# A change to a kernel

A Trainium2 kernel in raw Bass. Each change is traced through the code before it is run; then its result is given, and at the end why.

## The inputs

From the reference program:

~~~python
D_MODEL = 1024
BATCH = 1
SEQ = 256
DEPTH = 2
HEAD_DIM = 64
N_Q_HEADS = 8
N_KV_HEADS = 2
GQA_GROUP = N_Q_HEADS // N_KV_HEADS
ATTN_WIDTH = N_Q_HEADS * HEAD_DIM
KV_WIDTH = N_KV_HEADS * HEAD_DIM
QKV_COLS = ATTN_WIDTH + 2 * KV_WIDTH
CONV_WIDTH = D_MODEL - ATTN_WIDTH
IN_COLS = QKV_COLS + 3 * CONV_WIDTH
D_FF = 2752
BLOCK = 128
WINDOW = 128
N_BUCKETS = 32
MAX_DISTANCE = 128
GRID_W = 64
ROPE_THETA = 10000.0
SHORT_K = 3
HYENA_EMB = 33
HYENA_FILTER_WIDTH = 64
HYENA_MIN_DECAY = math.log(1e-2) / 0.3
HYENA_MAX_DECAY = math.log(1e-2) / 1.5
EPS = 1e-6
NEG_INF = -1e30
N_EVEN = (DEPTH + 1) // 2
N_ODD = DEPTH // 2
N_HEADS = D_MODEL // HEAD_DIM
A_HEADS = N_HEADS // 2
A_BRANCHES = ((128, 1), (512, 4), (2048, 16))
B_HEADS = N_HEADS - A_HEADS
B_Q_RANK = D_MODEL // 4
IDX_HEADS = 8
IDX_DIM = 32
TOPK_MAX = 256
C_HEADS = N_HEADS
C_KV_HEADS = C_HEADS // 8
C_WINDOW = 128
D_FF_2 = 2816
NUM_BUCKETS = 32
MAX_DISTANCE_2 = 2048
N_EVEN_2 = (DEPTH + 1) // 2
def setup_inputs(seed=0):
    out = dict(first_inputs(seed))
    for name, value in second_inputs(seed + 1).items():
        if name != "x":
            out[name + "_2"] = value
    return out
def setup_inputs(seed=0):
    import zlib
    import numpy as np
    out = dict(_drawn_inputs(seed))
    spreads = {}
    factors = {'rel_table': 2.869,
     'a_qk_g': 8.0,
     'a_sink': 8.0,
     'b_conv_b': 5.644,
     'c_qk_g': 8.0,
     'd_conv_b': 3.372,
     'd_f_b1': 3.349,
     'd_f_b2': 3.477,
     'd_f_b3': 3.146,
     'd_f_freq': 4.665,
     'final_g_2': 2.867,
     'hyb_cq_g_2': 4.24,
     'swa_sinks_2': 4.274}
    for name, (base, spread) in spreads.items():
        noise = np.random.default_rng([zlib.crc32(name.encode()), seed]).standard_normal(out[name].shape)
        drawn = base * np.exp(spread * noise) if base else spread * noise
        out[name] = __import__('jax').numpy.asarray(drawn.astype(out[name].dtype))
    for name, factor in factors.items():
        out[name] = (out[name] * factor).astype(out[name].dtype)
    return out
~~~

## The kernel

This version passes the check below. Parts that the changes do not touch are left out, as marked.

~~~python
import math
from contextlib import ExitStack
import numpy as np
import concourse.bass as bass
from concourse import mybir
F32 = mybir.dt.float32
BF16 = mybir.dt.bfloat16
ALU = mybir.AluOpType
ACT = mybir.ActivationFunctionType
AX = mybir.AxisListType
P = 128
D = 1024
KD = D // P
S = 256
# ... lines 15 to 19 left out
NEG = -1e30
# ... lines 21 to 28 left out
LAG = 2
# ... lines 30 to 36 left out
PAR = dict(bmod=144, ng1=48, ng2=48, fg=8, aqg=2, cqg=2, bcw=12, bcb=4, dcw=36, dcb=12, skip=4,
# ... lines 38 to 42 left out
HOT = 2048
# ... lines 44 to 49 left out
PAR_AT, PAR_W = offsets(PAR)
CST_AT, CST_W = offsets(CST)
CST0_AT, CST0_W = offsets(CST0)
STAGES = [("ffn", 66), ("ab", 26), ("ffn", 66), ("ffn", 66), ("cd", 26), ("ffn", 66),
          ("ffn", 66), ("hy", 33), ("ffn", 66), ("ffn", 66), ("sw", 18), ("ffn", 66)]
FIRST = []
# ... lines 56 to 65 left out
        f, after = FIRST[i], FIRST[i] + -(-blocks // 3)
# ... lines 67 to 78 left out
ENTRY, STEPS, OWN, LEAVE = split_groups()
# ... lines 80 to 93 left out
def spread(first, last, slots, less=0):
# ... lines 95 to 99 left out
RAW = (2, 3, 5)
# ... lines 101 to 141 left out
PAIRS = {
# ... lines 143 to 161 left out
def build(nc, stream, wmod, par, cst, cst0, xT, crow, out):
    scratch = nc.dram_tensor("bias_rows", (4, 16, 512), F32)
    with ExitStack() as ctx:
        def sb(name, shape, dt=F32):
            return ctx.enter_context(nc.sbuf_tensor(name, shape, dt))
        def sem(name):
            return ctx.enter_context(nc.semaphore(name))
# ... lines 169 to 175 left out
        ones = sb("ones", [P, P])
        x = sb("x", [P, KD, S])
        sq = sb("sq", [P, KD, S])
# ... lines 179 to 186 left out
        biasT = sb("biasT", [P, 16, 384])
        par_s = sb("par_s", [P, PAR_W])
        cst_s = sb("cst_s", [P, CST_W])
        modT = sb("modT", [P, NMOD, KD])
        ada = sb("ada", [P, 3, KD])
        rs = sb("rs", [P, S])
# ... lines 193 to 208 left out
        widx = sb("widx", [P, TT, 8])
        no_sink = sb("no_sink", [P, 1])
        mskb = sb("mskb", [P, TT, S], BF16)
# ... lines 212 to 217 stand in the diff
            if (g, k) >= (6, 4) and g < 8 and k % MODR < 2:
                return biasT[:].rearrange("p h c -> p (h c)")[:, 4096 + k % MODR * D:4096 + (k % MODR + 1) * D]
            return modw[:, k % MODR, :]
# ... lines 221 to 229 left out
        rope_c, rope_s = proj[:, 6:11, :], proj[:, 11:16, :]
        y_tmp = proj[:, 6:10, :].rearrange("p (b c) s -> p b (c s)", b=2)
        def backwards(c):
# ... lines 233 to 239 stand in the diff
        neg_sink = sb("neg_sink", [P, 24])
        raw_both = proj[:, 8:17, :].rearrange("p c s -> p (c s)")[:, 0:KD * (S + 2)].bitcast(BF16).rearrange("p (b k s) -> p b k s", b=2, s=S + 2)
        raw_hi, raw_lo, raw_shift = raw_both[:, 0, :, 0:S], raw_both[:, 1, :, 0:S], raw_both[:, :, :, S]
# ... lines 243 to 246 left out
        f_rows = wide[0:16, HOT:2 * HOT].rearrange("h (s j) -> h s j", s=4)
# ... lines 248 to 263 left out
        acc = ctx.enter_context(nc.psum_tensor("acc", [P, 4 * 512], F32))
        pwv = ctx.enter_context(nc.psum_tensor("pw", [P, (LAG + 1) * 512], F32))
        pw = [pwv[:, i * 512:(i + 1) * 512] for i in range(LAG + 1)]
# ... lines 267 to 270 left out
        def pa(name, i=0, w=1, rows=P):
            o, _ = PAR_AT[name]
            return par_s[0:rows, o + i:o + i + w]
# ... lines 274 to 284 left out
        inv_bank = (acc[:, 1536:1536 + S], pw[0][:, 0:S], pw[1][:, 0:S], pw[2][:, 0:S])
# ... lines 286 to 293 left out
        sums_set = sem("sums_set")
        spectrum_ready = sem("spectrum_ready")
        decay_in = sem("decay_in")
# ... lines 297 to 302 stand in the diff
        scaled, sum_ready, rsT_mm, rsT_ready = sem("scaled"), sem("sum_ready"), sem("rsT_mm"), sem("rsT_ready")
        sq_ready, ssq_ready = sem("sq_ready"), sem("ssq_ready")
        affine_ready, h_hi_ready, h_ready = sem("affine_ready"), sem("h_hi_ready"), sem("h_ready")
        gu_ready, silu_done, gated_ready = sem("gu_ready"), sem("silu_done"), sem("gated_ready")
        a_hi_ready, act_ready = sem("a_hi_ready"), sem("act_ready")
        x_updated, acc_done = sem("x_updated"), sem("acc_done")
        proj_mm, proj_evac = sem("proj_mm"), sem("proj_evac")
# ... lines 310 to 326 left out
        out_saved = sem("out_saved")
# ... lines 328 to 341 left out
        NSTAGE = len(STAGES)
        kinds = [kind for kind, _ in STAGES]
        evac_no = {i: n - (12 if i > kinds.index("cd") else 0) - (8 if i > kinds.index("hy") else 0) for i, n in proj_no.items()}
        STAGE_OF = {kind: i for i, (kind, _) in enumerate(STAGES)}
        AFTER = [FIRST[i] + -(-blocks // 3) for i, (_, blocks) in enumerate(STAGES)]
        ROOT = {}
        for i, (kind, _) in enumerate(STAGES):
            ROOT["norm", i] = len(ROOT) + 1
            if kind == "cd":
                ROOT["filter"] = len(ROOT) + 1
            if kind in ("ab", "cd", "hy"):
                ROOT[kind] = len(ROOT) + 1
# ... lines 354 to 360 stand in the diff
            return (pw[0][:], pw[1][:])[HY_BANKED.index(n) % 2]
        def pair_bank(kind, g):
            return 1024 if kind == "cd" else 1024 + g % 2 * 512
# ... lines 364 to 369 left out
        def _(sp):
            sp.dma_start(condb[:], bass.AP(crow.tensor, 0, [[0, P], [1, D]])).then_inc(cond_in, 16)
            def load_mod(g, k):
                held = 2 * MODR if g * KD + k < 2 * KD + MODR else MODR
                if g * KD + k >= held:
                    sp.wait_ge(mod_used, g * KD + k - held + 1)
                sp.dma_start(mod_slot(g, k), wmod[g, k]).then_inc(mod_load[k if g < 2 else k % MODR], 16)
            def load_pair(t):
                if t >= NT:
                    return
                if t >= LAND:
                    sp.wait_ge(lo_ready, PAIR_SPLIT[t - LAND])
                w = D if half(t) else 2 * D
                sp.dma_start(land[:, t % LAND].rearrange("p b n -> p (b n)")[:, 0:w], stream[t, :, 0:w]).then_inc(land_load[t % LAND], 16)
            def load_down(t):
# ... lines 385 to 387 left out
                if n >= LAND:
                    sp.wait_ge(lo_ready, SPLIT_NO[DOWN_TRIPLES[n - LAND], 2])
                sp.dma_start(land_d[:, n % LAND], stream[t, :, 2 * D:3 * D]).then_inc(down_load[n % LAND], 16)
# ... lines 391 to 393 left out
            sp.dma_start(x[:], xT).then_inc(x_in, 16)
            sp.dma_start(par_s[:, 0:PAR_FIRST], par[:, 0:PAR_FIRST]).then_inc(par_in, 16)
# ... lines 396 to 404 left out
            for i, (kind, blocks) in enumerate(STAGES):
                for n, t in enumerate(range(FIRST[i], AFTER[i])):
                    if n == 1 and i in MOD_AT and i and STAGES[i - 1][0] != "ffn":
                        sp.wait_ge(triple_used, FIRST[i])
                    for what, which in LOADS[i, n]:
                        if what == "mod":
                            load_mod(*which)
                        elif what == "pair":
                            load_pair(which)
                        else:
# ... lines 415 to 436 stand in the diff
            pool.wait_ge(rows_saved, 64)
            for sets, before in (([(0, 0, 8)], None), ([(1, 0, 8), (2, 8, 8)], "cd"), ([(3, 0, 16)], "hy")):
                if before == "cd":
                    pool.wait_ge(conv_done, 8)
                elif before == "hy":
                    pool.wait_ge(pair_b, pair_no[STAGE_OF["hy"]] + 8)
                for which, at, count in sets:
                    pool.dma_start(biasT[:, at:at + count, :],
# ... lines 445 to 448 left out
        def _(pe):
            mm = nc.tensor.matmul
            def await_triple(t, blocks=3):
                pe.wait_ge(lo_ready, SPLIT_NO[t, blocks - 1])
            def product(o, lhs, rhs, start, stop):
                mm(o, lhs[0], rhs[0], start=start, stop=False, skip_group_check=True)
                mm(o, lhs[0], rhs[1], start=False, stop=False, skip_group_check=True)
                return mm(o, lhs[1], rhs[0], start=False, stop=stop, skip_group_check=True)
            def weights(t, b, i, j, n=P):
                return [r[:, t % RING, b, i * n + j.start:i * n + j.stop] for r in (ring_hi, ring_lo)]
# ... lines 459 to 468 stand in the diff
                    pe.wait_ge(filt_act, l)
                else:
                    pe.wait_ge(decay_in, 16)
                    pe.wait_ge(root_ready, ROOT["norm", 2])
                mm(pssq[0:64, 0:S], pa(("fw1", "fw2", "fw3")[l], 0, 64, 64 if l else 33), fh(l - 1) if l else c0("zT", rows=33),
                   start=True, stop=True).then_inc(filt_mm, 1)
            def filter_tap(n):
# ... lines 476 to 478 left out
                mm(pssq[:], fh(2)[:, (n % 2) * P:(n % 2 + 1) * P], pa("fw4", (n // 2) * 512, 512, 64),
                   start=True, stop=True).then_inc(filt_mm, 1)
            def filter_spectrum():
                pe.wait_ge(sums_set, 2)
                mm(pw[2][:], ones[:], f_sq[:, 3, :], start=True, stop=True).then_inc(filt_mm, 1)
# ... lines 484 to 489 stand in the diff
                                   cs("CS"[c], tt * 256 + jt * P, P), src[:, tt, :], start=(tt == 0), stop=(tt == TT - 1))
                return m
            def sumsq_of_sum(n):
                pe.wait_ge(sum_ready, SUM_NO[n])
                mm(pssq[:, 0:S], ones[:], sq[:, 0, :], start=True, stop=True).then_inc(ssq_ready, 1)
            def turn_root(n):
                pe.wait_ge(root_ready, ROOT["norm", n])
                for tt in range(TT):
                    m = mm(pssq[:, tt:tt + 1], rs[0:1, tt * P:(tt + 1) * P], ones[0:1, 0:1], start=(tt == 0), stop=True,
# ... lines 499 to 505 stand in the diff
            def ffn(i):
                f0, t0 = ffn_no[i] * NFF, FIRST[i]
                def up(j):
                    await_triple(t0 + j, 1)
                    if f0 + j > LAG:
                        pe.wait_ge(act_ready, f0 + j - LAG)
                    if i in RAW and j in (LAG + 1, LAG + 2):
                        pe.wait_ge(raw_scaled, 2 * RAW.index(i) + 2)
                        pe.wait_ge(bias_out, 2 * RAW.index(i) + 2)
                    for b in range(1 if half(t0 + j) else 2):
                        if b:
                            if j == 1 and deferred(i):
                                sumsq_of_sum(i)
                            await_triple(t0 + j, 2)
                        for k in range(KD):
                            if i == 0 and j == UNSHIFTED and b == 0:
                                pe.wait_ge(h_ready, k + 1)
# ... lines 523 to 525 left out
                def up_first(j=0):
                    for k in range(KD):
                        pe.wait_ge(h_ready, KD * i + k + 1)
                        for b in range(2):
                            if k == 0:
                                await_triple(t0 + j, b + 1)
# ... lines 532 to 534 left out
                def up_raw(j):
                    pe.wait_ge(shift_ready, RAW.index(i) + 1)
                    for k in range(KD):
                        pe.wait_ge(raw_ready, KD * RAW.index(i) + k + 1)
                        if (j, k) == ((1, 1) if STAGES[i - 1][0] == "ab" else (0, KD - 1)):
                            sumsq_of_sum(i)
                        for b in range(2):
                            if k == 0:
                                await_triple(t0 + j, b + 1)
# ... lines 544 to 546 left out
                def up_plain(j):
                    for b in range(2):
                        await_triple(t0 + j, b + 1)
# ... lines 550 to 555 left out
                def shift0_products(j):
                    pe.wait_ge(shift0_ready, 1)
                    for b in range(2):
                        await_triple(t0 + j, b + 1)
# ... lines 560 to 564 left out
                def down(j, k):
                    if k == 0:
                        pe.wait_ge(act_ready, f0 + j + 1)
                        await_triple(t0 + j, 3)
# ... lines 569 to 612 left out
            def await_evac(n):
                if n in HY_VALUES:
                    pe.wait_ge(val_evac, HY_VALUES.index(n) + 1)
                else:
                    pe.wait_ge(proj_evac, evac_no[STAGE_OF["hy"]] + HY_OTHERS.index(n) + 1)
            def await_chunk(c):
                await_evac(CHUNKS["hy"].index(c))
            def chunk(i, kind, n):
                t, b = FIRST[i] + n // 3, n % 3
                bank = bank_of(kind, n)
                await_triple(t, b + 1)
# ... lines 624 to 709 left out
            def out_products(i, j, ks, first=0, last=KD - 1):
                n = STAGES[i][1] - KD + j
                t, b = FIRST[i] + n // 3, n % 3
                await_triple(t, b + 1)
# ... lines 714 to 727 left out
            def merge_rest(i, kind):
                g = pair_no[i] + len(PAIRS[kind])
                seen_ks = [k for ks in PART[kind].values() for k in ks]
                last = PAIRS[kind][-1][-1]
# ... lines 732 to 744 left out
                out_products(i, 2, low[0:1], -1, last).then_inc(acc_done, 1)
# ... lines 746 to 748 left out
                out_products(i, 3, low, -1, last).then_inc(acc_done, 1)
# ... lines 750 to 752 left out
                out_products(i, 5, high, -1, last).then_inc(triple_used if ab else acc_done, 1)
# ... lines 754 to 757 left out
                out_products(i, 7, high, -1, last).then_inc(triple_used, 1)
            def mixer_sw(i):
# ... lines 760 to 764 left out
                for p in range(10):
# ... lines 766 to 777 left out
                    out_part(i, "sw", p)
                    if p >= 2:
                        pair_values(i, "sw", p - 2)
# ... lines 781 to 788 stand in the diff
                    chunk(i, "ab", n)
                pe.wait_ge(qk_ready, 1)
                pe.wait_ge(bias_in, 16)
# ... lines 792 to 828 left out
            def z_spectrum(jt):
# ... lines 830 to 832 left out
                else:
                    pe.wait_ge(pair_e, pair_no[STAGE_OF["cd"]] + 4)
# ... lines 835 to 841 left out
            def inverse(jt, cts):
                pe.wait_ge(y_ready, jt + 1)
# ... lines 844 to 849 left out
            def merge_cd(i):
                lead = STAGES[i][1] - KD
                def out(j, ks):
                    n = lead + j
                    t, b = FIRST[i] + n // 3, n % 3
                    await_triple(t, b + 1)
# ... lines 856 to 867 left out
                for j in range(3):
                    out(j, range(4, KD))
                for j in range(3, KD):
# ... lines 871 to 877 stand in the diff
                for n in range(6, 11):
                    chunk(i, "cd", n)
                pe.wait_ge(qk_ready, 2)
# ... lines 881 to 913 left out
            def indexer(i):
                t, b = FIRST[i] + 7 // 3, 7 % 3
                await_triple(t, b + 1)
# ... lines 917 to 927 left out
            def queries_b(i):
                t, b = FIRST[i] + 8 // 3, 8 % 3
                await_triple(t, b + 1)
# ... lines 931 to 990 left out
                    if p < 9:
                        pair_turn(i, "hy", p - 1)
                merge_rest(i, "hy")
# ... lines 994 to 1000 stand in the diff
                    continue
                if kind == "ab":
                    pe.wait_ge(cst_in, 16)
# ... lines 1004 to 1015 left out
        def _(act):
            fn = nc.scalar.activation
# ... lines 1018 to 1020 left out
            fn(condb[:], condb[:], ACT.Silu).then_inc(cond_done, 1)
            def bias_rows():
                act.wait_ge(rest_in, 16)
                for which, n in enumerate((8, 8, 8, 16)):
                    act.wait_ge(filt_mm, which + 1)
                    fn(f_rows[0:n, which, :], acc[0:n, which * 512:(which + 1) * 512], ACT.Copy, scale=8.0).then_inc(rows_ready, 1)
            def filter_layer(l):
                act.wait_ge(filt_dve, l + 1)
                fn(fh(l), ft(0), ACT.Sin).then_inc(filt_act, 1)
            def filter_squares():
                act.wait_ge(sums_set, 1)
                fn(f_sq, f_sq, ACT.Square).then_inc(filt_act, 1)
            def inverse_root(what, dst, src, scale):
                fn(dst, src, ACT.Ln, scale=scale, bias=eps_col[:, 0:1]).then_inc(ln_done, 1)
                act.wait_ge(ln_done, ROOT[what])
                fn(dst, dst, ACT.Exp, scale=-0.5).then_inc(root_ready, 1)
            def root_of(n):
                act.wait_ge(ssq_ready, n + 1)
                inverse_root(("norm", n), rs[:], pssq[:, 0:S], 1.0 / D)
            def root_table():
# ... lines 1041 to 1050 stand in the diff
                for k in range(KD):
                    act.wait_ge(x_updated, KD * (n - 1) + k + 1)
                    fn(h_hi[:, k, :], x[:, k, :], ACT.Copy, scale=pa("ng2", (n - 6) * KD + k)).then_inc(h_hi_ready, 1)
                    if k % 2:
                        for q in (k - 1, k):
                            fn(sq[:, q, :], x[:, q, :], ACT.Square).then_inc(sq_ready, 1)
                split_high(ENTRY[n])
                if kind == "ffn":
                    split_high(STEPS[n, 0])
                if kind == "hy":
                    split_high(OWN[n][0:3])
# ... lines 1062 to 1064 left out
            def norm_raw(n):
                root_table()
                for k in range(KD):
                    act.wait_ge(x_updated, KD * (n - 1) + k + 1)
                    fn(raw_hi[:, k, :], x[:, k, :], ACT.Copy, scale=ada[:, 0, k:k + 1]).then_inc(raw_hi_ready, 1)
                    if k % 2:
                        for q in (k - 1, k):
                            fn(sq[:, q, :], x[:, q, :], ACT.Square).then_inc(sq_ready, 1)
# ... lines 1073 to 1075 left out
                for k in range(KD):
                    act.wait_ge(affine_ready, KD * n + k + 1)
                    fn(h_hi[:, k, :], h[:, k, :], ACT.Identity, bias=modT[:, 3 * n, k:k + 1]).then_inc(h_hi_ready, 1)
            def norm_plain():
                for k in range(KD):
                    act.wait_ge(affine_ready, k + 1)
                    fn(raw_hi[:, k, :], h[:, k, :], ACT.Copy).then_inc(plain_hi_ready, 1)
# ... lines 1083 to 1085 left out
            def hidden_plain(ks):
                for k in ks:
                    fn(h_hi[:, k, :], h[:, k, :], ACT.Identity, bias=modT[:, 1, k:k + 1]).then_inc(h_hi_ready, 1)
            def norm(n):
                if deferred(n):
                    norm_deferred(n)
                    return
                if n in RAW:
                    norm_raw(n)
                    return
# ... lines 1096 to 1115 stand in the diff
                for t, b in group:
                    if t >= NT:
                        continue
                    assert SPLITS[high[0]] == (t, b), (SPLITS[high[0]], t, b)
                    high[0] += 1
                    if b < 2:
                        act.wait_ge(land_load[t % LAND], 16 * (t // LAND + 1))
                    else:
                        act.wait_ge(down_load[DOWN_NO[t] % LAND], 16 * (DOWN_NO[t] // LAND + 1))
                    if t >= RING:
                        old = max(i for i in range(NSTAGE) if FIRST[i] <= t - RING)
                        if kinds[old] == "ffn" and b < 2:
                            act.wait_ge(gu_ready, ffn_no[old] * NFF + t - RING - FIRST[old] + 1)
                        else:
                            act.wait_ge(triple_used, t - RING + 1)
                    fn(ring_hi[:, t % RING, b, :], land[:, t % LAND, b, :] if b < 2 else land_d[:, DOWN_NO[t] % LAND, :],
                       ACT.Copy).then_inc(hi_ready, 1)
            def own_high(i, t, blocks=range(3)):
                split_high([(t, b) for b in blocks if (t, b) in OWN[i]])
            def silu(f, j):
                r = unit_rows(FIRST[i] + j)
                if i == 0 and j < UNSHIFTED:
                    act.wait_ge(gu_ready, j + 1)
                    act.wait_ge(bias0_out, min(j, 1) + 1)
                    fn(sig[:, j % 2, :], pw[j][:, 0:S], ACT.Silu, bias=bias0[:, 2 * j:2 * j + 1]).then_inc(silu_done, 1)
                elif i in RAW and j < 2:
                    act.wait_ge(raw_scaled, 2 * RAW.index(i) + j + 1)
                    act.wait_ge(bias_out, 2 * RAW.index(i) + j + 1)
                    fn(sig[:, j % 2, :], sig[:, j % 2, :], ACT.Silu, bias=bsb[:, 2 * j:2 * j + 1]).then_inc(silu_done, 1)
                elif deferred(i):
                    act.wait_ge(scaled, (f - 4) * NFF + j + 1)
                    fn(sig[:, j % 2, :], sig[:, j % 2, :], ACT.Silu).then_inc(silu_done, 1)
                else:
                    act.wait_ge(gu_ready, f * NFF + j + 1)
                    fn(sig[0:r, j % 2, :], pw[j % (LAG + 1)][0:r, 0:S], ACT.Silu).then_inc(silu_done, 1)
                act.wait_ge(gated_ready, f * NFF + j + 1)
                fn(a_hi[0:r, j % (LAG + 1), :], act_in[0:r, j % 2, :], ACT.Copy).then_inc(a_hi_ready, 1)
# ... lines 1153 to 1188 left out
            def pair_out(i, kind, p):
# ... lines 1190 to 1192 left out
                fn(o_hi[:, oc, :], acc[:, o:o + S], ACT.Copy).then_inc(pair_oh, 1)
# ... lines 1194 to 1208 left out
            def mixer_ab(i):
                t = FIRST[i] + 2
                def evac(n):
                    act.wait_ge(proj_mm, proj_no[i] + n + 1)
                    fn(proj[:, CHUNKS["ab"][n], :], pw[n % 2][:, 0:S], ACT.Copy).then_inc(proj_evac, 1)
# ... lines 1214 to 1412 left out
        def _(dve):
            v = nc.vector
            steps = [0]
            def done(ins):
                steps[0] += 1
                ins.then_inc(dve_step, 1)
                dve.wait_ge(dve_step, steps[0])
            def sinks():
                dve.wait_ge(rest_in, 16)
# ... lines 1422 to 1433 left out
            def filter_sums():
# ... lines 1435 to 1437 left out
                v.tensor_tensor(f_dif, f_taps[:, 1], f_taps[:, 0], ALU.subtract).then_inc(sums_set, 1)
            def filter_squares():
                dve.wait_ge(filt_act, 4)
                done(v.tensor_tensor(f_sq[:, 0:2, :], f_sq[:, 0:2, :], f_sq[:, 2:4, :], ALU.add))
                v.tensor_tensor(f_sq[:, 3, :], f_sq[:, 0, :], f_sq[:, 1, :], ALU.add).then_inc(sums_set, 1)
# ... lines 1443 to 1449 left out
            def mod_block(g, k):
# ... lines 1451 to 1458 left out
                if k == KD - 1:
                    o = PAR_AT["bmod"][0]
                    dve.wait_ge(mod_used, g * KD + KD)
                    v.tensor_tensor(modT[:, g, :], macc[:, g % 2, :], par_s[:, o + g * KD:o + (g + 1) * KD],
                                    ALU.add).then_inc(mod_done, 1)
# ... lines 1464 to 1469 left out
            def low_half(n, k):
                dve.wait_ge(h_hi_ready, KD * n + k + 1)
                v.scalar_tensor_tensor(h_lo[:, k, :], x[:, k, :], pa("ng2", (n - 6) * KD + k), h_hi[:, k, :],
                                       ALU.mult, ALU.subtract).then_inc(h_ready, 1)
            def norm_deferred(n):
                kind = STAGES[n][0]
                dve.wait_ge(sq_ready, KD * n + KD)
                done(v.tensor_tensor(sq[:, 0:4, :], sq[:, 0:4, :], sq[:, 4:8, :], ALU.add))
                done(v.tensor_tensor(sq[:, 0:2, :], sq[:, 0:2, :], sq[:, 2:4, :], ALU.add))
                v.tensor_tensor(sq[:, 0, :], sq[:, 0, :], sq[:, 1, :], ALU.add).then_inc(sum_ready, 1)
# ... lines 1480 to 1485 left out
            def raw_low(n, k):
                dve.wait_ge(raw_hi_ready, KD * RAW.index(n) + k + 1)
                v.scalar_tensor_tensor(raw_lo[:, k, :], x[:, k, :], ada[:, 0, k:k + 1], raw_hi[:, k, :],
                                       ALU.mult, ALU.subtract).then_inc(raw_ready, 1)
            def raw_out(n, j):
                dve.wait_ge(gu_ready, ffn_no[n] * NFF + j + 1)
                v.tensor_tensor(gu[:, j], raw_bank(n, j)[:, :, 0:S],
                                rs[:].unsqueeze(1).to_broadcast([P, 2, S]), ALU.mult).then_inc(raw_scaled, 1)
                v.tensor_copy(bsb[:, 2 * j:2 * j + 2], raw_bank(n, j)[:, :, S]).then_inc(bias_out, 1)
            def norm_raw(n):
                dve.wait_ge(sq_ready, KD * n + KD)
                done(v.tensor_tensor(sq[:, 0:4, :], sq[:, 0:4, :], sq[:, 4:8, :], ALU.add))
                done(v.tensor_tensor(sq[:, 0:2, :], sq[:, 0:2, :], sq[:, 2:4, :], ALU.add))
                v.tensor_tensor(sq[:, 0, :], sq[:, 0, :], sq[:, 1, :], ALU.add).then_inc(sum_ready, 1)
# ... lines 1500 to 1503 left out
            def scale_shift(n):
# ... lines 1505 to 1507 left out
                v.tensor_tensor(raw_shift[:, 1, :], modT[:, 3 * n, :], raw_shift[:, 0, :], ALU.subtract).then_inc(shift_ready, 1)
            def norm_plain():
# ... lines 1510 to 1512 left out
                for k in range(KD + 2):
                    if k < KD:
                        v.scalar_tensor_tensor(h[:, k, :], x[:, k, :], ada[:, 0, k:k + 1], rs[:], ALU.mult, ALU.mult).then_inc(affine_ready, 1)
                    if k >= 2:
                        dve.wait_ge(plain_hi_ready, k - 1)
                        v.tensor_tensor(raw_lo[:, k - 2, :], h[:, k - 2, :], raw_hi[:, k - 2, :], ALU.subtract).then_inc(plain_ready, 1)
# ... lines 1519 to 1526 left out
                v.tensor_tensor(shift0[:, 1, :], modT[:, 1, :], shift0[:, 0, :], ALU.subtract).then_inc(shift0_ready, 1)
            def hidden_plain(ks):
                for k in ks:
                    dve.wait_ge(h_hi_ready, k + 1)
                    v.scalar_tensor_tensor(h_lo[:, k, :], h[:, k, :], modT[:, 1, k:k + 1], h_hi[:, k, :],
                                           ALU.add, ALU.subtract).then_inc(h_ready, 1)
            def norm(n):
                if deferred(n):
                    norm_deferred(n)
                    return
                if n in RAW:
                    norm_raw(n)
                    return
                if n == 0:
                    norm_plain()
                    return
# ... lines 1543 to 1560 stand in the diff
                            ins = v.scalar_tensor_tensor(h_lo[:, c, :], h[:, c, :], modT[:, 3 * n, c:c + 1], h_hi[:, c, :],
                                                         ALU.add, ALU.subtract)
                        else:
                            ins = v.tensor_tensor(h_lo[:, c, :], h[:, c, :], h_hi[:, c, :], ALU.subtract)
                        ins.then_inc(h_ready, 1)
            low = [0]
            def split_low(group):
                for t, b in group:
                    if t >= NT:
                        continue
                    assert SPLITS[low[0]] == (t, b), (SPLITS[low[0]], t, b)
                    low[0] += 1
                    dve.wait_ge(hi_ready, SPLIT_NO[t, b])
                    v.tensor_tensor(ring_lo[:, t % RING, b, :], land[:, t % LAND, b, :] if b < 2 else land_d[:, DOWN_NO[t] % LAND, :],
# ... lines 1575 to 1580 stand in the diff
                    done(v.tensor_scalar(ada[:, 2, :], modT[:, 3 * i + 2, :], 1.0 if i % 3 == 1 else 0.5, None, ALU.mult))
                if i + 1 in RAW:
                    scale_shift(i + 1)
                for k in range(KD):
# ... lines 1585 to 1588 left out
                    if i >= 6:
                        if k % 2 == 0:
                            src = accv[:, k:k + 2, :]
                            if kinds[i] in PART:
                                src = pw[k // 2][:].rearrange("p (c s) -> p c s", s=S) if k < 4 else accv[:, k - 4:k - 2, :]
                            v.scalar_tensor_tensor(x[:, k:k + 2, :], src, 1.0 if i % 3 == 1 else 0.5, x[:, k:k + 2, :],
                                                   ALU.mult, ALU.add).then_inc(x_updated, 2)
# ... lines 1596 to 1607 stand in the diff
                                raw_low(i + 1, q)
                            else:
                                low_half(i + 1, q)
                if i + 1 in RAW:
                    raw_low(i + 1, KD - 2)
                    raw_low(i + 1, KD - 1)
                if deferred(i + 1):
                    low_half(i + 1, KD - 2)
                    low_half(i + 1, KD - 1)
            def ffn(i):
                f0, t0 = ffn_no[i] * NFF, FIRST[i]
                def gated_raw(j):
                    dve.wait_ge(bias_out, 2 * RAW.index(i) + j + 1)
                    dve.wait_ge(silu_done, f0 + j + 1)
                    dve.wait_ge(triple_used, t0 + j - LAG)
                    v.scalar_tensor_tensor(act_in[:, j, :], act_in[:, j, :], bsb[:, 2 * j + 1:2 * j + 2], sig[:, j, :],
                                           ALU.add, ALU.mult).then_inc(gated_ready, 1)
                    dve.wait_ge(a_hi_ready, f0 + j + 1)
                    v.tensor_tensor(a_lo[:, j, :], act_in[:, j, :], a_hi[:, j, :], ALU.subtract).then_inc(act_ready, 1)
# ... lines 1627 to 1629 left out
                def gated_plain(j):
# ... lines 1631 to 1639 left out
                    v.scalar_tensor_tensor(act_in[:, j % 2, :], pw[j][:, S:2 * S], bias0[:, 2 * j + 1:2 * j + 2], sig[:, j % 2, :],
                                           ALU.add, ALU.mult).then_inc(gated_ready, 1)
                    dve.wait_ge(a_hi_ready, j + 1)
                    v.tensor_tensor(a_lo[:, j, :], act_in[:, j % 2, :], a_hi[:, j, :], ALU.subtract).then_inc(act_ready, 1)
                    if j == 0:
                        dve.wait_ge(bias0_mm, 2)
                        v.tensor_copy(bias0[:, 2:2 * UNSHIFTED], acc[:, 1538:1536 + 2 * UNSHIFTED]).then_inc(bias0_out, 1)
                        hidden_plain(range(KD))
                    split_low(STEPS[i, j])
                def gated(j):
# ... lines 1650 to 1655 left out
                    if deferred(i):
                        dve.wait_ge(gu_ready, f0 + j + 1)
                        v.tensor_tensor(gu[:, j % 2], pw[j % (LAG + 1)][:].rearrange("p (b s) -> p b s", b=2),
                                        rs[:].unsqueeze(1).to_broadcast([P, 2, S]), ALU.mult).then_inc(scaled, 1)
# ... lines 1660 to 1666 left out
                    v.tensor_tensor(a_lo[0:r, j % (LAG + 1), :], act_in[0:r, j % 2, :], a_hi[0:r, j % (LAG + 1), :], ALU.subtract).then_inc(act_ready, 1)
# ... lines 1668 to 1727 left out
            def pair_out(i, kind, p):
# ... lines 1729 to 1731 left out
                v.tensor_tensor(o_lo[:, oc, :], acc[:, o:o + S], o_hi[:, oc, :], ALU.subtract).then_inc(pair_o, 1)
# ... lines 1733 to 1989 left out
            def gate_conv(i, c):
# ... lines 1991 to 1998 left out
                v.tensor_tensor(o_lo[:, 4 + c, :], u, o_hi[:, 4 + c, :], ALU.subtract).then_inc(conv_done, 1)
# ... lines 2000 to 2032 left out
            for k in range(KD):
                if k == KD - 1:
                    dve.wait_ge(par_in, 16)
                    dve.wait_ge(x_in, 16)
# ... lines 2037 to 2053 left out
def _constants():
    f = np.float32
    cst = np.zeros((P, CST_W), f)
    cst0 = np.zeros((P, CST0_W), f)
    def put(dst, at, name, value):
        o, w = at[name]
        dst[:value.shape[0], o:o + value.shape[1]] = value
# ... lines 2061 to 2087 left out
    put(cst0, CST0_AT, "decay", decay.reshape(TT, P, 512).transpose(1, 0, 2).reshape(P, TT * 512))
    rel = np.arange(512) - 255
    def bucket(n, exact, top, span):
        large = exact + (np.log(np.maximum(n, 1).astype(f) / f(exact)) / f(math.log(span)) * f(top - exact)).astype(np.int32)
        return np.where(n < exact, n, np.minimum(large, top - 1))
    both = np.where(rel > 0, 16, 0) + bucket(np.abs(rel), 8, 16, 128 / 8)
    d = np.maximum(-rel, 0)
    causal_bucket = bucket(d, 16, 32, 2048 / 16)
    seen = (d <= 128).astype(int) + (d % 4 == 0) + (d % 16 == 0)
    seen = np.where(rel > 0, 0, seen)
    masks = [np.where(np.abs(rel) <= 128, 0.0, NEG),
# ... lines 2099 to 2109 stand in the diff
    f = np.float32
    par = np.zeros((P, PAR_W), f)
    def put(name, value):
        o, w = PAR_AT[name]
        value = np.asarray(value, f)
        assert value.shape[1] == w, (name, value.shape)
        par[:value.shape[0], o:o + w] = value
    def cols(m):
        m = np.asarray(m, f)
        m = m.reshape(-1, m.shape[-1] // P, P)
        return m.transpose(2, 0, 1).reshape(P, -1)
# ... lines 2121 to 2125 left out
        put(name, np.concatenate([a[src][0].T, a[src][0].T], axis=0))
    put("bcw", cols(a["b_conv_w"][0]))
    put("bcb", cols(a["b_conv_b"]))
    put("dcw", cols(a["d_conv_w"][0]))
    put("dcb", cols(a["d_conv_b"]))
    put("skip", cols(a["d_skip"]))
    put("hcq", cols(a["hyb_cq_g_2"]))
    put("sinkA", np.repeat(a["a_sink"], P, axis=0))
    put("sinkC", np.repeat(a["swa_sinks_2"], P, axis=0))
    put("fw1", a["d_f_w1"][0])
    put("fw2", a["d_f_w2"][0])
    put("fw3", a["d_f_w3"][0])
# ... lines 2138 to 2146 stand in the diff
    blocks = np.zeros((NT, 3, P, D), f)
    flat = blocks.reshape(NT * 3, P, D)
    def tiles(w):
        n = w.shape[1] // P
        return w.reshape(KD, P, n, P).transpose(2, 1, 0, 3).reshape(n, P, D)
    def ffn(t, w1, w3, w2):
        if not half(t + HALF):
            for b, w in enumerate((w1, w3)):
                blocks[t:t + NFF, b] = tiles(w)
            blocks[t:t + NFF, 2] = w2.reshape(NFF, P, D)
            return
        whole = [j for j in range(NFF) if j != HALF]
        last = P * len(whole)
# ... lines 2160 to 2166 left out
    def heads(w, axis, n):
        shape = list(w.shape)
        shape[axis:axis + 1] = [n, HD]
        return np.take(w.reshape(shape), halves(n), axis=axis).reshape(w.shape)
# ... lines 2171 to 2198 left out
        for part in parts:
# ... lines 2200 to 2203 left out
def kernel(**inputs):
# ... lines 2205 to 2207 left out
    cst, cst0 = _constants()
# ... lines 2209 to 2221 left out
~~~

## The check

Each version is built for the chip and then run in the instruction-level simulator with its race detector on. The run must end, and the outputs must be finite and agree with the reference within bounds. A version can fail by a data race, a semaphore race, a deadlock, NaN or inf, wrong values, a read of memory that it has not written, or a refusal by the build. The simulator fills memory that was never written with NaN and refuses most reads of bytes that still belong to an earlier tile. The race detector takes semaphore waits and drains, with what follows from them, as order. Queue order serves between TensorE's matmuls and transposes, except in the row-tile case below; on another engine it does not order a compute instruction's write after an earlier compute instruction's read, whatever the distance. It also counts as data races, when nothing orders them, two engines on one PSUM bank and 32-partition quadrant, reads included; two matmuls from different row tiles of one tiling mode into one bank and quadrant; and two Pool instructions in which different Q7 cores both read or both write the same 16 partitions, the cores being counted from each operand's start partition. A wait on an engine's compute instruction covers its earlier compute instructions. Most reads of SBUF or PSUM bytes last written under another tensor's name are refused, padding included.

## Change 1, to the kernel above

~~~diff
--- before.py
+++ after.py
@@ -212,6 +212,8 @@
         anti_b = sb("anti_b", [P, P], BF16)
         warmed = sb("warmed", [1, 1])
         eps_col = sb("eps_col", [P, 1])
+        tab_b = sb("tab_b", [P, 24], BF16)
+        tab_r = sb("tab_r", [P, 24])
         def mod_slot(g, k):
             if g < 2 and k >= MODR:
                 return biasT[:].rearrange("p h c -> p (h c)")[:, 2048 + (k - MODR) * D:2048 + (k - MODR + 1) * D]
@@ -233,7 +235,8 @@
             return bass.AP(proj[:].tensor, proj[:, c, P - 1:P].offset, [[proj[:].ap[0][0], P], [P, TT], [-1, P]])
         def backwards_qb(c):
             return bass.AP(qb[:].tensor, qb[:, c, P - 1:P].offset, [[qb[:].ap[0][0], P], [P, TT], [-1, P]])
-        oh_s = biasT[:].rearrange("p h c -> p (h c)")[:, 0:HOT]
+        oh_s = biasT[:].rearrange("p h c -> p (h c)")[:, 0:HOT // 2]
+        oh_b = oh_s.bitcast(BF16)
         late_s = sq[:].rearrange("p k s -> p (k s)")[:, 0:CST0_W - HOT]
         wide = biasT[:].rearrange("p h c -> p (h c)")
         zc = qb
@@ -297,6 +300,7 @@
         mod_done = sem("mod_done")
         par_in, rest_in, cst_in, cst0_in, x_in = sem("par_in"), sem("rest_in"), sem("cst_in"), sem("cst0_in"), sem("x_in")
         ones_set = sem("ones_set")
+        tab_step, sums_joined, fg_scaled = sem("tab_step"), sem("sums_joined"), sem("fg_scaled")
         cond_done = sem("cond_done")
         filt_mm, filt_dve, filt_act = sem("filt_mm"), sem("filt_dve"), sem("filt_act")
         rows_ready, rows_saved, bias_in = sem("rows_ready"), sem("rows_saved"), sem("bias_in")
@@ -354,7 +358,8 @@
         ROOT["norm", NSTAGE] = len(ROOT) + 1
         def deferred(n):
             return 6 <= n < NSTAGE
-        SUM_NO = {n: m + 1 for m, n in enumerate([n for n in range(NSTAGE) if n in RAW or 6 <= n])}
+        SUM_NO = {n: m + 1 for m, n in enumerate([n for n in range(NSTAGE) if n in RAW or n == 4 or 6 <= n])}
+        JOINED = (1, NSTAGE)
         def hy_bank(n):
             if n < 6:
                 return (pw[0][:], pw[1][:], acc[:, 0:512], acc[:, 512:1024], acc[:, 1024:1536], acc[:, 1536:2048])[n]
@@ -415,22 +420,33 @@
                             load_down(which)
                     if i == 0 and n == 10:
                         sp.dma_start(par_s[:, PAR_FIRST:PAR_W], par[:, PAR_FIRST:PAR_W]).then_inc(rest_in, 16)
-                        sp.dma_start(oh_s[0:33, :], cst0[0:33, 0:HOT]).then_inc(cst0_in, 16)
+                        sp.dma_start(oh_s[0:99, :], cst0[0:99, 0:HOT // 2]).then_inc(cst0_in, 16)
                     if i == 0 and n == 15:
                         sp.dma_start(cst_s[:], cst).then_inc(cst_in, 16)
                     if i == 2 and n == 0:
                         sp.wait_ge(ssq_ready, 3)
                         sp.dma_start(late_s, cst0[:, HOT:CST0_W]).then_inc(decay_in, 16)
-            for k in range(0, KD, 2):
-                sp.wait_ge(affine_ready, KD * 6 + k + 2)
-                sp.dma_start(out[:, k:k + 2, :], h[:, k:k + 2, :]).then_inc(out_saved, 16)
-            sp.wait_ge(out_saved, 64)
+            for k, n in ((0, 2), (2, 2), (4, 2), (6, 1), (7, 1)):
+                sp.wait_ge(affine_ready, KD * 6 + k + n)
+                sp.dma_start(out[:, k:k + n, :], h[:, k:k + n, :]).then_inc(out_saved, 16)
+            sp.wait_ge(out_saved, 80)
         @block.gpsimd
         def _(pool):
             g = nc.gpsimd
             g.memset(eps_col[:], EPS)
             g.memset(no_sink[:], 3e38).then_inc(no_sink_set, 1)
             g.memset(ones[:], 1.0).then_inc(ones_set, 1)
+            def table_step(n, ins):
+                ins.then_inc(tab_step, 1)
+                pool.wait_ge(tab_step, n)
+            tab = par_s[:, PAR_AT["tab1"][0]:PAR_AT["tab1"][0] + 24]
+            pool.wait_ge(rest_in, 16)
+            table_step(1, g.tensor_copy(tab_b[:], tab))
+            table_step(2, g.tensor_tensor(tab_r[:], tab, tab_b[:], ALU.subtract))
+            table_step(3, g.tensor_copy(tab_b[32:64], tab_r[32:64]))
+            table_step(4, g.tensor_copy(tab_b[64:96], tab_r[64:96]))
+            table_step(5, g.tensor_tensor(tab_r[64:96], tab_r[64:96], tab_b[64:96], ALU.subtract))
+            table_step(6, g.tensor_copy(tab_b[64:96], tab_r[64:96]))
             pool.wait_ge(rows_ready, 4)
             for which, n in enumerate((8, 8, 8, 16)):
                 pool.dma_start(scratch[which, 0:n, :], f_rows[0:n, which, :]).then_inc(rows_saved, 16)
@@ -459,10 +475,10 @@
             def hidden(k, j=slice(0, S)):
                 return [h_hi[:, k, j], h_lo[:, k, j]]
             def filter_start():
-                pe.wait_ge(rest_in, 16)
+                pe.wait_ge(tab_step, 6)
                 pe.wait_ge(cst0_in, 16)
-                for i, (tab, o, n) in enumerate((("tab1", 0, 8), ("tab2", 0, 8), ("tab2", 8, 8), ("tab2", 0, 16))):
-                    mm(acc[0:n, i * 512:(i + 1) * 512], pa(tab, o, n, 33), oh_s[0:33, i * 512:(i + 1) * 512],
+                for i, (o, n) in enumerate(((0, 8), (8, 8), (16, 8), (8, 16))):
+                    mm(acc[0:n, i * 512:(i + 1) * 512], tab_b[0:99, o:o + n], oh_b[0:99, i * 512:(i + 1) * 512],
                        start=True, stop=True).then_inc(filt_mm, 1)
             def filter_layer(l):
                 if l:
@@ -484,6 +500,8 @@
                 spectrum(f_sum, f_dif).then_inc(filt_mm, 1)
             def spectrum(a, b):
                 for c, src in enumerate((a, b)):
+                    if c:
+                        sumsq_of_sum(STAGE_OF["cd"])
                     for jt in range(TT):
                         for tt in range(TT):
                             m = mm(acc[:, (2 * c + jt) * 512:(2 * c + jt + 1) * 512],
@@ -499,7 +517,9 @@
                            skip_group_check=True)
                 m.then_inc(rsT_mm, 1)
             def sumsq(n):
-                for k in range(KD):
+                if n:
+                    pe.wait_ge(sums_joined, JOINED.index(n) + 1)
+                for k in (0, 2, 4, 5, 6, 7) if n else range(KD):
                     pe.wait_ge(sq_ready, KD * n + k + 1)
                     m = mm(pssq[:, 0:S], ones[:], sq[:, k, :], start=(k == 0), stop=(k == KD - 1))
                 m.then_inc(ssq_ready, 1)
@@ -781,8 +801,17 @@
                     if 1 <= p <= 8:
                         pair_turn(i, "sw", p - 1)
                 merge_rest(i, "sw")
+            def first_chunks(i):
+                await_triple(FIRST[i], 2)
+                for k in range(KD):
+                    pe.wait_ge(h_ready, KD * i + k + 1)
+                    m = [product(pw[b][:, 0:S], weights(FIRST[i], b, k, slice(0, P)), hidden(k), start=(k == 0), stop=(k == KD - 1))
+                         for b in range(2)]
+                for last in m:
+                    last.then_inc(proj_mm, 1)
             def mixer_ab(i):
-                for n in range(7):
+                first_chunks(i)
+                for n in range(2, 7):
                     chunk(i, "ab", n)
                 head_norms(1)
                 for n in range(7, 11):
@@ -871,7 +900,8 @@
                     out(j, range(KD))
             def mixer_cd(i):
                 filter_spectrum()
-                for n in range(6):
+                first_chunks(i)
+                for n in range(2, 6):
                     chunk(i, "cd", n)
                 head_norms(2)
                 rotate()
@@ -994,7 +1024,7 @@
             pe.wait_ge(ones_set, 1)
             sumsq(0)
             for i, (kind, blocks) in enumerate(STAGES):
-                if i and not deferred(i) and i not in RAW:
+                if i == 1:
                     sumsq(i)
                 if kind == "ffn":
                     ffn(i)
@@ -1041,10 +1071,12 @@
                 nc.scalar.preload_act_table_set("natural_log_exp_and_others")
             def warm(func):
                 fn(warmed[:], ones[0:1, 0:1], func)
+            def square(n, k):
+                act.wait_ge(x_updated if n else x_in, KD * (n - 1) + k + 1 if n else 16)
+                fn(sq[:, k, :], x[:, k, :], ACT.Square).then_inc(sq_ready, 1)
             def squares(n):
                 for k in range(KD):
-                    act.wait_ge(x_updated if n else x_in, KD * (n - 1) + k + 1 if n else 16)
-                    fn(sq[:, k, :], x[:, k, :], ACT.Square).then_inc(sq_ready, 1)
+                    square(n, k)
             def norm_deferred(n):
                 kind = STAGES[n][0]
                 root_table()
@@ -1096,20 +1128,26 @@
                 if n == 0:
                     norm_plain()
                     return
-                if n:
-                    root_table()
-                    squares(n)
-                    if n < NSTAGE:
-                        split_high(ENTRY[n])
+                root_table()
+                if n == NSTAGE:
+                    for k in range(KD):
+                        square(n, k)
+                        if k >= 3 and k % 2:
+                            for q in (k - 3, k - 2):
+                                fn(h[:, q, :], x[:, q, :], ACT.Copy, scale=pa("fg", q)).then_inc(fg_scaled, 1)
                     root_of(n)
-                for k in range(KD if n < NSTAGE else 0):
+                    return
+                squares(n)
+                split_high(ENTRY[n])
+                root_of(n)
+                for k in range(KD):
                     act.wait_ge(affine_ready, KD * n + k + 1)
                     if n < 6:
                         ins = fn(h_hi[:, k, :], h[:, k, :], ACT.Identity, bias=modT[:, 3 * n, k:k + 1])
                     else:
                         ins = fn(h_hi[:, k, :], h[:, k, :], ACT.Copy)
                     ins.then_inc(h_hi_ready, 1)
-                if n < NSTAGE and STAGES[n][0] == "ffn":
+                if STAGES[n][0] == "ffn":
                     warm(ACT.Silu)
             high = [0]
             def split_high(group):
@@ -1543,18 +1581,29 @@
                 if n < 6:
                     dve.wait_ge(mod_done, 3 * n + 2)
                     done(v.scalar_tensor_tensor(ada[:, 0, :], modT[:, 3 * n + 1, :], 1.0, pa("ng1", n * KD, KD), ALU.add, ALU.mult))
-                if 0 < n < NSTAGE:
-                    split_low(ENTRY[n][0:1])
+                if n == 4:
+                    done(join(n, slice(0, 4, 2), slice(4, 6)))
+                    done(join(n, slice(0, 4, 2), slice(6, 8)))
+                    v.tensor_tensor(sq[:, 0, :], sq[:, 0, :], sq[:, 2, :], ALU.add).then_inc(sum_ready, 1)
                 dve.wait_ge(root_ready, ROOT["norm", n])
+                if n == NSTAGE:
+                    last_norm()
+                    return
                 hidden_of(n)
-                if 0 < n < NSTAGE:
-                    split_low(ENTRY[n][1:])
+                split_low(ENTRY[n])
+            def last_norm():
+                for k in range(0, KD - 2, 2):
+                    dve.wait_ge(fg_scaled, k + 2)
+                    v.tensor_tensor(h[:, k:k + 2, :], h[:, k:k + 2, :], rs[:].unsqueeze(1).to_broadcast([P, 2, S]),
+                                    ALU.mult).then_inc(affine_ready, 2)
+                for k in (KD - 2, KD - 1):
+                    v.scalar_tensor_tensor(h[:, k, :], x[:, k, :], pa("fg", k), rs[:], ALU.mult, ALU.mult).then_inc(affine_ready, 1)
             def hidden_of(n):
                 for k in range(KD + 2):
                     if k < KD:
-                        g = ada[:, 0, k:k + 1] if n < 6 else pa("ng2", (n - 6) * KD + k) if n < NSTAGE else pa("fg", k)
+                        g = ada[:, 0, k:k + 1] if n < 6 else pa("ng2", (n - 6) * KD + k)
                         v.scalar_tensor_tensor(h[:, k, :], x[:, k, :], g, rs[:], ALU.mult, ALU.mult).then_inc(affine_ready, 1)
-                    if k >= 2 and n < NSTAGE:
+                    if k >= 2:
                         c = k - 2
                         dve.wait_ge(h_hi_ready, KD * n + c + 1)
                         if n < 6:
@@ -1575,6 +1624,20 @@
                                     ring_hi[:, t % RING, b, :], ALU.subtract).then_inc(lo_ready, 1)
             def own_low(i, t, blocks=range(3)):
                 split_low([(t, b) for b in blocks if (t, b) in OWN[i]])
+            def join(n, into, other):
+                dve.wait_ge(sq_ready, KD * n + other.stop)
+                return v.tensor_tensor(sq[:, into, :], sq[:, into, :], sq[:, other, :], ALU.add)
+            def join_early(n, k):
+                if n not in JOINED and n != 4:
+                    return
+                if k == 3:
+                    done(join(n, slice(0, 1), slice(1, 2)))
+                if k == 5:
+                    ins = join(n, slice(2, 3), slice(3, 4))
+                    if n in JOINED:
+                        ins.then_inc(sums_joined, 1)
+                    else:
+                        done(ins)
             def residual(i):
                 if i < 6:
                     dve.wait_ge(mod_done, 3 * i + 3)
@@ -1596,12 +1659,14 @@
                             if k >= 2 and deferred(i + 1):
                                 low_half(i + 1, k - 2)
                                 low_half(i + 1, k - 1)
+                            join_early(i + 1, k + 1)
                         continue
                     gate = ada[:, 2, k:k + 1]
                     src = accv[:, k, :]
                     if kinds[i] in PART:
                         src = pw[k // 2][:, k % 2 * S:(k % 2 + 1) * S] if k < 4 else accv[:, k - 4, :]
                     v.scalar_tensor_tensor(x[:, k, :], src, gate, x[:, k, :], ALU.mult, ALU.add).then_inc(x_updated, 1)
+                    join_early(i + 1, k)
                     if k >= 3 and k % 2 and (deferred(i + 1) or i + 1 in RAW):
                         for q in (k - 3, k - 2):
                             if i + 1 in RAW:
@@ -2099,11 +2164,16 @@
              np.where(seen > 0, np.log(np.maximum(seen, 1)), NEG),
              np.where(rel <= 0, 0.0, NEG),
              np.where((rel <= 0) & (d <= 127), 0.0, NEG)]
-    oh = np.zeros((33, 4, 512), f)
+    oh = np.zeros((99, 4, 512), f)
     for s, b in enumerate((both, causal_bucket, causal_bucket, causal_bucket)):
-        oh[b, s, np.arange(512)] = 1.0
-        oh[32, s] = masks[s]
-    put(cst0, CST0_AT, "oh", oh.reshape(33, 2048))
+        for part in range(3):
+            oh[32 * part + b, s, np.arange(512)] = 1.0
+        rest = masks[s].astype(f)
+        for part in range(3):
+            oh[96 + part, s] = (rest.view(np.uint32) & np.uint32(0xFFFF0000)).view(f)
+            rest = rest - oh[96 + part, s]
+    tops = (oh.reshape(99, 2048).view(np.uint32) >> np.uint32(16)).astype(np.uint16)
+    put(cst0, CST0_AT, "oh", np.ascontiguousarray(tops).view(f))
     return cst, cst0
 FIRST_SCALE = [1, 0] + list(range(2, NMOD))
 def _params(a):
@@ -2138,9 +2208,8 @@
     put("fw4", a["d_f_w4"][0])
     put("fb", np.stack([a["d_f_b1"][0], a["d_f_b2"][0], a["d_f_b3"][0]], axis=1))
     put("ff", a["d_f_freq"].T)
-    one = np.ones((1, 16), f)
-    put("tab1", np.concatenate([a["rel_table"], one[:, :8]], axis=0))
-    put("tab2", np.concatenate([a["rel_bias_table_2"], one], axis=0))
+    for name, table in (("tab1", a["rel_table"]), ("tab2", a["rel_bias_table_2"])):
+        put(name, np.concatenate([table, table, table, np.ones((3, table.shape[1]), f)], axis=0))
     return par
 def _stream(a):
     f = np.float32
~~~

### Trace

1. Hunks in order.
 - New SBUF `tab_b` (bf16) and `tab_r`; `oh_s` halved to 1024 words, with bf16 view `oh_b`.
 - New semaphores `tab_step`, `sums_joined`, `fg_scaled`; `SUM_NO` gains 4; `JOINED = (1, NSTAGE)`.
 - SP loads `oh_s[0:99]` and saves the output in five DMAs.
 - Pool splits the tables into three bf16 parts.
 - PE: `filter_start` in bf16; `sumsq_of_sum` inside `spectrum`; a shorter `sumsq`; `first_chunks`; the loop's `sumsq(i)` kept only for i = 1.
 - ACT: `square`, and a last norm that scales x into `h`.
 - DVE: joins of `sq`, `last_norm`, and `split_low(ENTRY[n])` moved behind `hidden_of`.
 - Host: 99-row one-hot and tables.

2. Tables. The host stacks 32+32+32 table rows and 3 rows of ones. Pool step 1 rounds everything, step 2 leaves the remainder, step 3 fills rows 32–63 with the second part, and steps 4–6 fill rows 64–95 with the third. Rows 96–98 stay 1.0. Do different Q7 cores collide on partitions 32–63? Each step ends in `pool.wait_ge(tab_step, n)`, and the Trainium skill's GPSIMD page asks for exactly such a wait. All operands are SBUF. `tab` is read after `rest_in` 16, and the DMA fills all partitions.

3. Column offsets 0, 8, 16, 8 replace tab1:0, tab2:0, tab2:8, tab2:0. They agree if tab2 follows tab1 with widths 8 and 16; that `PAR` line is left out. The masks are cut into three truncated 8-bit parts, which cover fp32's 24 bits, with -1e30 finite in each. The uint16 array (99, 2048) views as 1024 floats, and `oh_b` reads it back under `biasT`. PE waits `tab_step` 6, which follows `rest_in`, so the fw reads remain covered.

4. Output. Does the count reach? `last_norm` increments 2, 2, 2, 1, 1; SP waits 48+2, +4, +6, +7, +8. Five DMAs give 80. ACT raises `fg_scaled` after k = 3, 5, 7 to 2, 4, 6; DVE waits 2, 4, 6. Columns 6 and 7 come straight from x. It balances.

5. Joins for n = 1. At k = 3 DVE has issued x updates 0–3, then waits `sq_ready` 10, which ACT reaches from x updates 0 and 1. At k = 5 it waits 12 and raises `sums_joined` to 1. PE then sums blocks 0, 2, 4, 5, 6, 7. For n = 12 the calls come with k+1 = 3 and 5, after pairs are updated, waiting 98 and 100. ACT's interleaved scaling waits on nothing new. No cycle here.

6. Joins for n = 4. sq0+=sq1, sq2+=sq3, then (0,2)+=(4,5), waiting 38, then (0,2)+=(6,7), waiting 40, then sq0+=sq2 with `sum_ready`. Each intermediate passes through `done`. The `SUM_NO` order is 2, 3, 4, 5, …, so 4 gets 3, the third increment. `ssq_ready` still becomes 5 for n = 4.

7. `first_chunks`. Banks pw[0] and pw[1], blocks 0 and 1 of the first triple, columns k·128: the weights match n = 0, 1 with `t = FIRST[i] + n // 3`. The two accumulations are in separate banks. Each increment sits on its own last matmul. Both blocks must be split before the first evacuation; whether `ENTRY` holds both depends on `split_groups`, left out. Moving `split_low(ENTRY[n])` later does not make `hidden_of` depend on PE.

8. The removed block: `sumsq(4)` stood before `mixer_cd`. Its loop waited `sq_ready` up to KD·4+8 = 40. ACT raises that only after `x_updated` reaches 32, so after DVE read every `accv[:, k, :]` of stage 3 in `v.scalar_tensor_tensor(x[:, k, :], src, gate, ...)`. That wait therefore also ordered PE's next write of `acc` behind the residual's reads.

9. What stands there now? `mixer_cd` begins with `filter_spectrum()`: `pe.wait_ge(sums_set, 2)`, a matmul into pw[2], then `spectrum`. With c = 0 there is no other wait: jt = 0, 1 write `acc[:, 0:512]` and `acc[:, 512:1024]`, banks holding columns k = 0–3 of the residual. Only at c = 1 does `sumsq_of_sum(4)` wait `sum_ready` 3, which covers banks 2 and 3 alone. pw[2] is safe: the last down products waited `act_ready`, behind every read of pw.

10. Could `sums_set` 2 close it? DVE raises it in `filter_squares`. If that call came after `residual(3)` and before norm 4's root wait, order would follow. If it came after `norm(4)`, DVE would wait for a root whose sum PE computes only after `sums_set`, a cycle. If it came before `residual(3)`, nothing orders the two. The call site is left out. The shown evidence points early: the layers start at `ROOT["norm", 2]`, and the decay lies in `sq` from stage 2, which stage 3's squares overwrite, so the taps must be done within stage 2. The sums depend only on the taps, and ACT's squares only on `sums_set` 1.

11. With an early `sums_set`, PE leaves the last down products of stage 3 and at once writes acc bank 0, while DVE, released by `acc_done`, reads `accv[:, 0, :]` and on. The Trainium skill's PSUM page says TensorE writing and VectorE reading one bank and quadrant is a collision that hardware does not arbitrate. The printed lines show no other wait between.

12. Weighing: tables, output split and joins count out. The lost order on acc banks 0 and 1 is the strongest fault, open only to the unseen place of `filter_squares`; a deadlock from that same place, or from `ENTRY`, is less likely. The expectation is a data race between the residual of stage 3 and the filter spectrum.

Verdict before the run: it fails with a data race (chance of passing: 42 in 100).

### Result

The version failed with a data race.

~~~text
PsumBankConflict: PSUM bank conflict (core 0): PE WRITE(acc) and the earlier DVE READ(acc) both use PSUM bank 0, partitions 0-31, and nothing orders them: the earlier instruction is DVE instruction #779 and engine PE is only synchronized with DVE instructions through #775.
Prior Instruction I-23795 : DVE TensorScalarPtr out=[dt.float32@x_set+256:[[2048, 128], [1, 256]]] in=[dt.float32@acc_set+256:[[2048, 128], [1, 256]], dt.float32@ada_set+17:[[24, 128], [1, 1]], dt.float32@x_set+256:[[2048, 128], [1, 256]]] op0=AluOpType.mult reverse0=False op1=AluOpType.add reverse1=False apply_transpose=False is_tensor_scalar_addr=False is_scalar_tensor_tensor=True is_tensor_tensor_scan=False negate_second_output=False  update:S[x_updated]++1
Current Instruction I-7328 :  PE Matmult out=[dt.float32@acc_set:[[2048, 128], [1, 512]]] in=[dt.float32@qb_set:[[1024, 128], [1, 512]], dt.float32@cst_s_set+1024:[[3584, 128], [1, 128]]] start_tensor_calc=True stop_tensor_calc=False tile_size=(128, 128) tile_position=(0, 0) 
~~~

## Trying a fix

Step 9 found this. I-7328 is the Matmult opening `spectrum` in acc bank 0; DVE #779 is the residual's k = 1 update, offset 256, beyond the covered #775. Only c = 0 lacks order: `x_updated` 28, four columns into stage 3, covers banks 0 and 1.

~~~diff
--- before.py
+++ after.py
@@ -503,4 +503,6 @@
                     if c:
                         sumsq_of_sum(STAGE_OF["cd"])
+                    else:
+                        pe.wait_ge(x_updated, KD * (STAGE_OF["cd"] - 1) + KD // 2)
                     for jt in range(TT):
                         for tt in range(TT):
~~~

The wait, 8·3 + 4 = 28, puts the residual's reads of columns 0 to 3 before PE's writes to banks 0 and 1; `sum_ready` 3 already covers banks 2 and 3. DVE raises 28 before its first join, and stage 3's down products precede the wait in PE's queue, so no cycle appears. The remaining risk is a later fault hidden until now, such as the last norm's reuse of `h`, whose left-out users cannot be checked. Chance of passing: 80 in 100.

The patched version passed the check.

The message names bank 0, and the code shows the same gap for bank 1; with both ordered the check passes; no later fault shows in the simulator, and the version was not run on a chip. The patch cures the fault and keeps the change. Its single wait for 28 orders slightly more than the rule asks: bank 0 needs only 26, since columns 2 and 3 lie in bank 1. The doubt over `h` in the forecast was a guess at left-out users.

## Why change 1 failed

The deciding rule, in the check's text and on the Trainium skill's PSUM page, is that two engines must not use one bank and quadrant unordered, reads included. Before the change, the waits of `sumsq(4)` protected these lines. By that page, where the two accesses meet in time, a chip raises `PSUM_COLLISION` and the read mostly gets wrong data; PE could also overwrite unread sums, so harm is possible (not run).

The trace in hindsight. The trace reached the real cause. Step 8 decided it, by listing the waits that left with `sumsq(4)`; step 9 then showed that `sum_ready` 3 covers banks 2 and 3 alone.

Step 10 rested on a left-out line, the call site of `filter_squares`, and inferred an early `sums_set` from the decay in `sq`. The message agrees: PE passed that wait while synchronized only through #775. The deadlock doubts of steps 10 and 12, over `filter_squares` and `ENTRY`, are settled for the simulator: the patched version changes neither and ends. The same pass settles the table offsets of step 3 there.

To carry over. When a change removes or moves a wait, list what else that wait ordered, and check that any two engines' uses of one PSUM bank and quadrant, reads included, are still ordered.
